# A change to a kernel

A Trainium2 kernel in Tile. Each change is traced through the code before it is run; then its result is given, and at the end why.

## The inputs

From the reference program:

~~~python
D_MODEL = 1024
BATCH = 1
SEQ = 256
DEPTH = 2
DEC_BATCH = 8
DEC_SEQ = 8
PAST_LEN = 2048
PAGE_SIZE = 128
N_MIXERS = 2
N_LRU = (DEPTH + 1) // 2
N_RWKV = DEPTH // 2
D_RNN = D_MODEL
LRU_BLOCKS = 4
LRU_BLOCK_W = D_RNN // LRU_BLOCKS
CONV_W = 4
RG_C = 8.0
HEAD_SIZE = 64
RWKV_HEADS = D_MODEL // HEAD_SIZE
D_DECAY_LORA = 64
D_AAA_LORA = 64
D_MV_LORA = 32
D_GATE_LORA = 160
D_FF = 2816
FFN_RES = 0.5
N_MOD = 9
NORM_EPS = 1e-6
GN_EPS = HEAD_SIZE * 1e-5
kernel_name = 'hybrid_rglru_rwkv7_adaln_macaron_step'
~~~

The reference program's inputs, by name, type and shape:

~~~text
x_prompt: float32 [1, 256, 1024]
x_sample: float32 [8, 8, 1024]
state_lru_h: float32 [1, 8, 1024]
state_lru_conv: float32 [1, 8, 3, 1024]
state_rwkv_shift: float32 [1, 8, 1024]
state_rwkv_wkv: float32 [1, 8, 16, 64, 64]
c_prompt: float32 [1, 1024]
c_sample: float32 [8, 1024]
ada_w: float32 [2, 1024, 9216]
ada_b: float32 [2, 9216]
ffn_w_in: float32 [2, 2, 1024, 5632]
ffn_w_out: float32 [2, 2, 2816, 1024]
lru_w_in: float32 [1, 1024, 2048]
lru_conv_w: float32 [1, 4, 1024]
lru_conv_b: float32 [1, 1024]
lru_gate_w: float32 [1, 4, 256, 512]
lru_gate_b: float32 [1, 4, 512]
lru_lambda: float32 [1, 1024]
lru_w_out: float32 [1, 1024, 1024]
rwkv_mu: float32 [1, 6, 1024]
rwkv_w_rkv: float32 [1, 3, 1024, 1024]
rwkv_w_o: float32 [1, 1024, 1024]
rwkv_w0: float32 [1, 1024]
rwkv_w1: float32 [1, 1024, 64]
rwkv_w2: float32 [1, 64, 1024]
rwkv_a0: float32 [1, 1024]
rwkv_a1: float32 [1, 1024, 64]
rwkv_a2: float32 [1, 64, 1024]
rwkv_v0: float32 [0, 1024]
rwkv_v1: float32 [0, 1024, 32]
rwkv_v2: float32 [0, 32, 1024]
rwkv_g1: float32 [1, 1024, 160]
rwkv_g2: float32 [1, 160, 1024]
rwkv_k_k: float32 [1, 1024]
rwkv_k_a: float32 [1, 1024]
rwkv_r_k: float32 [1, 16, 64]
rwkv_ln_w: float32 [1, 1024]
rwkv_ln_b: float32 [1, 1024]
final_gain: float32 [1024]
~~~

## The kernel

This version passes the check below. Parts that the changes do not touch are left out, as marked.

~~~python
from contextlib import ExitStack
import numpy as np
import concourse.bass as bass
import concourse.tile as tile
from concourse import mybir
from concourse._compat import with_exitstack
F32 = mybir.dt.float32
F32R = mybir.dt.float32r
AF = mybir.ActivationFunctionType
ALU = mybir.AluOpType
PSUM = bass.MemoryType.PSUM
DRAM = bass.MemoryType.DRAM
D = 1024
NT = D // 128
TP, NB, TS = 256, 8, 8
T = TP + NB * TS
# ... lines 17 to 23 left out
DECAY = float(np.exp(-0.5))
# ... lines 25 to 73 left out
def trunk_kernel(ctx: ExitStack, tc: tile.TileContext, I: dict, O: dict, upto=99):
    nc = tc.nc
    const = ctx.enter_context(tc.tile_pool(name="const", bufs=1))
    big = ctx.enter_context(tc.tile_pool(name="big", bufs=1))
# ... lines 78 to 80 left out
    X = [big.tile([128, NT, T], F32, tag="x", name="x")]
# ... lines 82 to 86 left out
    eye = const.tile([128, 128], F32, name="eye")
# ... lines 88 to 93 left out
    def v(name, i):
        return vec[:, V[name], i:i + 1]
    def s3(ap):
        return ap.rearrange("p (b t) -> p b t", t=TS)
# ... lines 98 to 108 left out
    class Ada:
# ... lines 110 to 121 left out
        def finish(self):
# ... lines 123 to 129 left out
            dst = mod[:, m:m + 2].rearrange("p m (h c) b -> p (m h) c b", h=2)
            bias = adab[:, m:m + 2].rearrange("p m (h c u) -> p (m h) c u", h=2, u=1)
# ... lines 132 to 141 left out
    class Norm:
# ... lines 143 to 151 left out
        def scale(self, i):
# ... lines 153 to 169 left out
        def tile(self, i):
            if self.sc is not None:
                if i == 0:
                    self.shift_cols()
                self.scale(i)
            self.stats(i)
        def finish(self, psum, tag="ada"):
# ... lines 177 to 188 left out
    st = {}
    def item(blocks, fn):
        items.append((blocks, fn))
    def ada_items(p, halves=(0, 1)):
        out = []
        for k in range(NT):
            for h in halves:
                def fn(w, k=k, h=h):
                    if (k, h) == (0, halves[0]):
                        st["ada", p] = Ada(p, halves, stat, st["psum"])
                    st["ada", p].step(w[0], k, h)
                out.append(([(I["ada_w"][p, k, h], False, 1024)], fn))
        out.append(([], None))
        out.append(([], lambda w: st["ada", p].finish()))
        return out
# ... lines 204 to 211 left out
            ps = st["psum"] = es.enter_context(tc.tile_pool(name=f"ffps{l}{s}", bufs=1, space=PSUM))
# ... lines 213 to 265 left out
    def lru_items(nxt):
        out = []
        L = {}
        def seg(t):
            return t[:, 0:TP + 3], t[:, TP + 3:CW].rearrange("p (b t) -> p b t", t=TS + 3)
        def start(w):
            es = L["es"] = ExitStack()
            P = L["p"] = es.enter_context(tc.tile_pool(name="lru", bufs=1))
            L["t"] = es.enter_context(tc.tile_pool(name="lrut", bufs=2))
            st["psum"] = es.enter_context(tc.tile_pool(name="lrups", bufs=1, space=PSUM))
# ... lines 276 to 282 left out
                L[n] = P.tile([128, NT, T], dt, name="L" + n)
            st["norm"].finish(st["psum"])
        out.append(([], start))
        def rec(w, i):
# ... lines 287 to 302 left out
            for o, src, w_ in ((xc[:, 0:TP], p_, TP), (s3(xc[:, TP:T]), s_, TS)):
                sl = (lambda j: src[:, j:j + TP]) if w_ == TP else (lambda j: src[:, :, j:j + TS])
                nc.vector.tensor_scalar(o, sl(0), v("cw0", i), v("conv_b", i), op0=ALU.mult, op1=ALU.add)
                for j in (1, 2, 3):
                    nc.vector.scalar_tensor_tensor(out=o, in0=sl(j), scalar=v(f"cw{j}", i), in1=o, op0=ALU.mult, op1=ALU.add)
            nc.scalar.copy(out=L["xch"][:, i], in_=xc)
            nc.vector.tensor_tensor(out=L["xcl"][:, i], in0=xc, in1=L["xch"].bitcast(F32)[:, i], op=ALU.subtract)
            if i == NT - 1:
                nc.scalar.dma_start(out=O["conv"], in_=L["nconv"])
        for i in range(NT):
            out.append(([(I["lru_in"][NT + i], True, 1024)], lambda w, i=i: rec(w, i)))
        def gates(w, n):
            psum, tmp = st["psum"], L["t"]
            wh, wl = w[0]
            for s in range(2):
                i = 2 * n + s
                for g, dst, b in ((0, "r", "gb_r"), (1, "a", "gb_i")):
# ... lines 320 to 327 left out
                    nc.scalar.activation(out=L[dst][:, i], in_=ps[:, :T], func=AF.Sigmoid, bias=v(b, i))
                nc.vector.tensor_tensor(out=L["xc"][:, i], in0=L["xc"][:, i], in1=L["a"][:, i], op=ALU.mult)
        def recur(w, n):
# ... lines 331 to 333 left out
            for i in ii:
                a, r = L["a"][:, i], L["r"][:, i]
                nc.scalar.activation(out=a, in_=r, func=AF.Exp, scale=cls[:, i:i + 1])
                th[i] = tmp.tile([128, T], F32, tag="th", name="th")
                nc.scalar.activation(out=th[i], in_=r, func=AF.Tanh, scale=ncls[:, i:i + 1])
                sq = tmp.tile([128, T], F32, tag="sqa", name="sqa")
                nc.scalar.activation(out=sq, in_=a, func=AF.Square)
                nc.vector.scalar_tensor_tensor(out=th[i], in0=sq, scalar=1.0, in1=th[i], op0=ALU.add, op1=ALU.mult)
            for i in ii:
                nc.scalar.activation(out=th[i], in_=th[i], func=AF.Sqrt)
            for i in ii:
                a, u = L["a"][:, i], L["xc"][:, i]
                nc.vector.tensor_tensor(out=u, in0=u, in1=th[i], op=ALU.mult)
                a0, u0 = s3(a[:, TP:T])[:, :, 0], s3(u[:, TP:T])[:, :, 0]
                t = tmp.tile([128, NB], F32, tag="ah", name="ah")
                nc.vector.tensor_tensor(out=t, in0=a0, in1=L["h0"][:, i], op=ALU.mult)
                nc.vector.tensor_tensor(out=u0, in0=u0, in1=t, op=ALU.add)
                nc.vector.memset(a0, 0.0)
                hs = L["r"][:, i]
                nc.vector.tensor_tensor_scan(hs, a, u, 0.0, op0=ALU.mult, op1=ALU.add)
                nc.gpsimd.tensor_copy(out=L["nh"][:, i, 0:1], in_=hs[:, TP - 1:TP])
                nc.gpsimd.tensor_copy(out=L["nh"][:, i, 1:9], in_=s3(hs[:, TP:T])[:, :, TS - 1])
            if n == 3:
                nc.scalar.dma_start(out=O["lru_h"], in_=L["nh"])
        def gate(w, i):
# ... lines 359 to 362 left out
            nc.scalar.copy(out=sr, in_=ps[:, T:NC])
            g = L["gb"][:, i]
            nc.vector.tensor_tensor(out=g, in0=ps[:, :T], in1=rstd, op=ALU.mult)
            nc.vector.tensor_tensor(out=s3(g[:, TP:T]), in0=s3(g[:, TP:T]), in1=bc(sr[:, 1:9]), op=ALU.add)
            nc.vector.tensor_scalar(g[:, 0:TP], g[:, 0:TP], sr[:, 0:1], None, op0=ALU.add)
        def mix(i0, i1):
# ... lines 369 to 371 left out
            for i in range(i0, i1):
                y = tmp.tile([128, T], F32, tag="y", name="y")
                nc.vector.tensor_tensor(out=y, in0=L["r"][:, i], in1=L["gb"][:, i], op=ALU.mult)
                nc.scalar.copy(out=L["yh"][:, i], in_=y)
                nc.vector.tensor_tensor(out=L["yl"][:, i], in0=y, in1=L["yh"].bitcast(F32)[:, i], op=ALU.subtract)
        for n in range(4):
            out.append(([(I["lru_gate"][n], True, 1024)], lambda w, n=n: gates(w, n)))
            out.append(([(I["lru_in"][2 * n], True, 1024)], lambda w, n=n: gate(w, 2 * n)))
            out.append(([], lambda w, n=n: recur(w, n)))
            out.append(([(I["lru_in"][2 * n + 1], True, 1024)], lambda w, n=n: gate(w, 2 * n + 1)))
# ... lines 382 to 385 left out
            ps = st["psum"].tile([128, 512], F32, tag="mm", bufs=5, name="po")
# ... lines 387 to 391 left out
        for m in range(NT):
            out.append(([(I["lru_out"][m], True, 1024)], lambda w, m=m: outm(w, m)))
        return out
    def final(w):
        es = ExitStack()
        ps = es.enter_context(tc.tile_pool(name="fps", bufs=1, space=PSUM))
# ... lines 398 to 400 left out
        for i in range(NT):
            nc.vector.scalar_tensor_tensor(out=y[:, i], in0=X[0][:, i], scalar=v("gain", i), in1=rstd, op0=ALU.mult, op1=ALU.mult)
            if i % 2:
                (nc.sync if i % 4 == 1 else nc.scalar).dma_start(out=O["y"][:, i - 1:i + 1], in_=y[:, i - 1:i + 1])
        es.close()
    def rwkv_items(nxt):
        out = []
        R = {}
        C5 = 5
        def it(fn, blocks=()):
            out.append((list(blocks), fn))
        def c5(ap):
            return ap.rearrange("p (c t) -> p c t", t=64)
        def start(w):
            st["adatag"] = "p7"
            es = R["es"] = ExitStack()
# ... lines 417 to 423 stand in the diff
            R["h"] = P.tile([128, NT, T], F32, tag="h", name="h")
            R["d"] = P.tile([128, NT, T], F32, tag="d", name="d")
            R["AR"] = P.tile([128, NT, C5, 2, 64], F32, name="AR")
            R["MS"] = P.tile([128, 16, 2, 64], F32, name="MS")
            R["bv"] = P.tile([128, NT, T], F32, name="bv")
            R["zwa"] = P.tile([128, 2, T], F32, name="zwa")
            R["sg"] = P.tile([128, 2, T], F32, name="sg")
            R["PC"] = P.tile([128, NT, 12], F32, name="PC")
            R["nd2"] = P.tile([64, NT, C5, 2], F32, name="nd2")
            R["nsh"] = P.tile([128, NT, 9], F32, name="nsh")
            R["gneps"] = P.tile([128, 1], F32, name="gneps")
            nc.gpsimd.memset(R["gneps"], GN_EPS)
            nc.gpsimd.memset(R["zwa"], 0.0)
# ... lines 437 to 442 stand in the diff
            h, d = R["h"][:, i], R["d"][:, i]
            sc, sh = mod[:, 13, i], mod[:, 12, i]
            nc.vector.tensor_tensor(out=h, in0=X[0][:, i], in1=rstd, op=ALU.mult)
            nc.scalar.activation(out=h[:, 0:TP], in_=h[:, 0:TP], func=AF.Identity, scale=sc[:, 0:1], bias=sh[:, 0:1])
            hs, ds = s3(h[:, TP:T]), s3(d[:, TP:T])
            nc.vector.tensor_tensor(out=hs, in0=hs, in1=bc(sc[:, 1:9]), op=ALU.mult)
            nc.vector.tensor_tensor(out=hs, in0=hs, in1=bc(sh[:, 1:9]), op=ALU.add)
            nc.vector.tensor_tensor(out=d[:, 1:TP], in0=h[:, 0:TP - 1], in1=h[:, 1:TP], op=ALU.subtract)
            nc.gpsimd.tensor_scalar(d[:, 0:1], h[:, 0:1], -1.0, None, op0=ALU.mult)
            nc.gpsimd.tensor_tensor(out=ds[:, :, 1:], in0=hs[:, :, 0:TS - 1], in1=hs[:, :, 1:], op=ALU.subtract)
            nc.gpsimd.tensor_tensor(out=ds[:, :, 0], in0=R["shift"][:, i], in1=hs[:, :, 0], op=ALU.subtract)
            nc.gpsimd.tensor_copy(out=R["nsh"][:, i, 0:1], in_=h[:, TP - 1:TP])
            nc.gpsimd.tensor_copy(out=R["nsh"][:, i, 1:9], in_=hs[:, :, TS - 1])
            if i == NT - 1:
                nc.scalar.dma_start(out=O["shift"], in_=R["nsh"])
                R["xd"] = R["dram"].tile([128, NT, T], F32, name="x_dram")
                nc.scalar.dma_start(out=R["xd"], in_=X[0])
        def xm(j, i, o):
            nc.vector.scalar_tensor_tensor(out=o, in0=R["d"][:, i], scalar=v(f"mu{j}", i), in1=R["h"][:, i],
                                           op0=ALU.mult, op1=ALU.add)
        def part(i, j, o):
            t = R["tp"].tile([128, T], F32, tag="xm", bufs=4, name="xm")
            xm(j, i, t)
            nc.scalar.copy(out=o[0][:, i], in_=t)
            nc.vector.tensor_tensor(out=o[1][:, i], in0=t, in1=o[0].bitcast(F32)[:, i], op=ALU.subtract)
        def pair(*at):
            return tuple(pool.tile([128, NT, T], F32R, tag=n, name="xm" + n) for pool, n in at)
        def lora_start(w):
            R["xm", 1] = pair((big, "xh"), (big, "xl"))
            R["lw"] = R["p"].tile([128, NT, 288], F32, tag="MPb", name="lw")
            nc.scalar.dma_start(out=R["lw"], in_=I["lora1"])
        it(lora_start)
        def lora(w, i):
            if i == 0:
                R["ps_l"] = [st["psum"].tile([128, 512], F32, tag=f"p{n}", name="ps_l") for n in (2, 3, 4)]
            pw, pa, pb = R["ps_l"]
            lw = R["lw"][:, i]
            kw = dict(start=(i == 0), stop=(i == NT - 1))
            for j, o, c0, c1 in ((3, pw[0:64], 0, 64), (4, pw[64:128], 64, 128), (5, pa, 128, 256), (5, pb[0:32], 256, 288)):
                if c0 < 256:
# ... lines 483 to 489 stand in the diff
                nc.scalar.activation(out=R["sg"][:, 0], in_=pa[:, :T], func=AF.Sigmoid)
                nc.scalar.activation(out=R["sg"][0:32, 1], in_=pb[0:32, :T], func=AF.Sigmoid)
# ... lines 492 to 498 stand in the diff
            it(fn, bl)
        def proj(w, j, i):
            ps = st["psum"].tile([128, 512], F32, tag=f"p{i % 2}", name="ps_p")
            mm3(ps, T, w[0], R["xm", j], 0, NT, True, True)
            return ps
        def proj_rk(w, j, i):
            ps = proj(w, j, i)
            nc.scalar.copy(out=R["AR"][:, i, :, 1 - j, :], in_=c5(ps[:, :T]))
        def part_r(w, i):
            if i == 0:
                R["xm", 0] = pair((big, "x"), (R["p"], "MPb"))
            part(i, 0, R["xm", 0])
        def part_v(w, i):
            if i == 0:
                R["xm", 2] = pair((big, "xh"), (big, "xl"))
            part(i, 2, R["xm", 2])
        def prep_start(w):
            P, tp = R["p"], R["tp"]
            R["Dp"] = [tp.tile([128, C5, 2, 2, 64], F32, name=f"Dp{b}") for b in range(2)]
            for t in R["Dp"]:
                nc.gpsimd.memset(t[64:128, :, 0], 0.0)
                nc.gpsimd.memset(t[0:64, :, 1], 0.0)
            R["MP"] = {0: P.tile([128, 32, 2, 64], F32, tag="MPa", name="MP")}
            R["Dt"] = {}
            R["Mp"] = R["dram"].tile([64, 64, 64], F32, name="Mp")
            R["Ms"] = R["dram"].tile([16, 64, 64], F32, name="Ms")
        def mp(m):
            return R["MP"][m // 32][:, m % 32]
        def prep(w, i):
            tp, psum = R["tp"], st["psum"]
            AR = R["AR"][:, i]
            if i % 4 == 0:
                R["Dt"][i // 4] = R["p"].tile([128, 4, C5, 128], F32, tag="hd"[i // 4], name="Dt")
            if i == 4:
                R["MP"][1] = R["p"].tile([128, 32, 2, 64], F32, tag="MPb", name="MP")
            MP, MS = R["MP"][i // 4][:, 8 * (i % 4):8 * (i % 4) + 8], R["MS"][:, 2 * i:2 * i + 2]
            k, r = AR[:, :, 0, :], AR[:, :, 1, :]
            Dp = R["Dp"][i % 2]
            w2a2 = w[0]
            zw = psum.tile([128, 512], F32, tag="p2", name="zw")
            nc.tensor.matmul(zw[:, :T], w2a2[:, :128], R["zwa"][:, 0], start=True, stop=True)
            za = psum.tile([128, 512], F32, tag="p3", name="za")
            nc.tensor.matmul(za[:, :T], w2a2[:, :128], R["zwa"][:, 1], start=True, stop=True)
            L = tp.tile([128, T], F32, tag="L", bufs=1, name="L")
# ... lines 543 to 554 stand in the diff
            Ps = Pd[:, 260:].rearrange("p (b t) -> p b t", t=9)
            nc.gpsimd.memset(Pp[:, :, 0], 1.0)
# ... lines 557 to 578 stand in the diff
            for c in range(C5):
                nc.tensor.matmul(pn[0:64, c * 64:c * 64 + 64], sq[:, c * 64:c * 64 + 64], R["sel"], start=True, stop=True)
            pb = psum.tile([128, 512], F32, tag="p3", name="pb")
            nc.tensor.matmul(pb[:, :T], R["bones"], pr, start=True, stop=True)
            nc.scalar.copy(out=R["bv"][:, i], in_=pb[:, :T])
            nd2 = R["nd2"][:, i]
            nc.vector.tensor_scalar(nd2, c5(pn[0:64, :T])[:, :, 0:2], 1e-24, -2.0, op0=ALU.max, op1=ALU.mult)
            nc.vector.reciprocal(out=nd2, in_=nd2)
            for n, (c0, c1) in enumerate(((0, 2), (2, 4), (4, 5))):
                g = psum.tile([128, 2, 2, 128], F32, tag=f"p{4 + n % 2}", name="g")
                for c in range(c0, c1):
                    for h in range(2):
                        nc.tensor.matmul(g[:, c - c0, h], Dp[:, c, h].rearrange("p e t -> p (e t)"),
                                         AR[:, c].rearrange("p e t -> p (e t)"), start=True, stop=True)
                m = R["mask"][:, 0 if n < 2 else 1]
                nn = 2 * (c1 - c0)
                o = MP[:, 4 * n:4 * n + 4] if n < 2 else MS
                nc.vector.tensor_tensor(out=o.rearrange("p m e t -> p m (e t)"),
# ... lines 597 to 615 stand in the diff
            if i < NT:
                it(lambda w, i=i: proj_rk(w, 0, i), [(I["rkv"][0, i], True, 1024)])
            for k in range(2 * i, 2 * i + 2):
                if k < NT:
                    it(lambda w, k=k: part_v(w, k))
            if i:
                it(lambda w, i=i - 1: prep(w, i), [(I["w2a2"][i - 1], False, 128)])
        def solve(N, X, tm, n):
            Xf = X.rearrange("p s t -> p (s t)")
            nc.gpsimd.memset(Xf, 0.0)
            nc.gpsimd.memset(Xf[:, 0:n * n:n + 1], 1.0)
            for q in range(n - 1, 0, -1):
                t = tm.rearrange("p s t -> p (s t)")[:, 0:q * (n - q)].rearrange("p (s t) -> p s t", t=n - q)
                nc.vector.tensor_tensor(out=t, in0=N[:, 0:q, q:q + 1].to_broadcast([128, q, n - q]),
                                        in1=X[:, q:q + 1, q:n].to_broadcast([128, q, n - q]), op=ALU.mult)
                nc.vector.tensor_tensor(out=X[:, 0:q, q:n], in0=X[:, 0:q, q:n], in1=t, op=ALU.add)
        def diag(d, n, b):
            return d[:, n * b:n * b + n, n * b:n * b + n]
# ... lines 634 to 640 stand in the diff
            ti = R["ti"] = es.enter_context(tc.tile_pool(name="inv", bufs=1))
            N = ti.tile([128, 8, 8], F32, name="Ns")
            X = ti.tile([128, 8, 8], F32, name="Xs")
            tm = ti.tile([128, 8, 8], F32, name="ts")
            for b in range(NB):
                (nc.sync if b % 2 else nc.scalar).dma_start(out=N[16 * b:16 * b + 16], in_=diag(R["Ms"], TS, b))
            solve(N, X, tm, 8)
            for b in range(NB):
                (nc.sync if b % 2 else nc.scalar).dma_start(out=diag(R["Ms"], TS, b), in_=X[16 * b:16 * b + 16])
            nc.sync.dma_start(out=R["MS"][0:64, :, 0], in_=R["Ms"].rearrange("m s t -> s m t"))
        def invert_p(w):
            ti = R["ti"]
            N = ti.tile([128, 32, 32], F32, tag="N", name="N")
            X = ti.tile([128, 32, 32], F32, tag="X", name="X")
# ... lines 655 to 667 stand in the diff
            R["X0T"] = [ti.tile([32, 32, 32], F32, tag=n, name="X0T") for n in ("N", "tm")]
            R["XD"] = ti.tile([128, 2, 16, 32], F32, tag="X", name="XD")
            for e in range(2):
                nc.scalar.dma_start(out=R["X0T"][e], in_=R["xt"][32 * e:32 * e + 32].rearrange("m s t -> s m t"))
            for q in range(4):
                nc.sync.dma_start(out=R["XD"][32 * q:32 * q + 32, 0], in_=xd[1, 16 * q:16 * q + 16].rearrange("m s t -> s m t"))
            for b in range(2):
                s = slice(32 * b, 32 * b + 32)
                for a in range(2):
                    (nc.sync if b else nc.scalar).dma_start(out=R["MP"][a][s, :, 0, s],
                                                            in_=xd[b, 32 * a:32 * a + 32].rearrange("m s t -> s m t"))
        it(invert_s)
        it(invert_p)
        def vproj_all(w, i):
            ps = proj(w, 2, i)
            nc.scalar.copy(out=R["v"][:, i], in_=ps[:, :T])
        def v_start(w):
            R["v"] = big.tile([128, NT, T], F32, tag="x", name="v")
        def v_tok(w, i):
# ... lines 687 to 695 stand in the diff
                for c in range(c0, c1):
                    nc.tensor.matmul(vt[64:128, c - c0], vv[:, c * 64:c * 64 + 64], eye, start=True, stop=True)
                nc.scalar.copy(out=uv[:, c0:c1].rearrange("p c h v -> p c (h v)"), in_=vt[64:128, 0:c1 - c0])
            nc.vector.tensor_tensor(out=R["bv"][:, i], in0=R["bv"][:, i], in1=vv, op=ALU.mult)
# ... lines 700 to 712 stand in the diff
            y = psum.tile([128, 16, 32], F32, tag="p3", name="x01")
            for j in range(16):
                for q in range(4):
                    m = 16 * q + j
                    nc.tensor.matmul(z[32 * q:32 * q + 32, j], mp(m)[0:32, 0, 32:64], R["X0T"][m // 32][:, m % 32],
                                     start=True, stop=True)
            zs = R["XD"][:, 1]
            nc.vector.tensor_copy(out=zs, in_=z)
            for j in range(16):
                for q in range(4):
                    s = slice(32 * q, 32 * q + 32)
                    nc.tensor.matmul(y[s, j], zs[s, j], R["XD"][s, 0, j], start=True, stop=True)
            for q in range(4):
                nc.vector.tensor_copy(out=R["MP"][q // 2][0:32, 16 * (q % 2):16 * (q % 2) + 16, 0, 32:64], in_=y[32 * q:32 * q + 32])
        def reload(w):
            X[0] = big.tile([128, NT, T], F32, tag="x", name="x")
            nc.scalar.dma_start(out=X[0], in_=R["xd"])
# ... lines 730 to 736 stand in the diff
            nc.scalar.copy(out=uv[0:64, 0:4], in_=ps[0:64])
            nc.gpsimd.memset(R["MP"][i // 4][64:128, 8 * (i % 4):8 * (i % 4) + 8, 0], 0.0)
        for i in range(NT):
            it(lambda w, i=i: w0(w, i))
        def uvd(i):
            return R["UV"][i // 4][:, i % 4], R["Dt"][i // 4][:, i % 4]
        def smp(w, i):
            tp, psum = R["sp"], st["psum"]
            AR, M = R["AR"][:, i, 4], R["MS"][:, 2 * i:2 * i + 2]
            uv, dt = uvd(i)
            S0 = w[0].rearrange("p (b h v) -> p b h v", b=NB, h=2)
            ars = tp.tile([128, 4, 2, 16], F32, tag="ars", bufs=2, name="ars")
            nc.scalar.copy(out=ars.rearrange("p b e t -> p e b t"), in_=AR.rearrange("p e (b t) -> p e b t", t=16))
# ... lines 750 to 752 left out
            for b in range(NB):
                q, r = b // 4, 32 * (b % 4)
                nc.tensor.matmul(p1[r:r + 32, q], ars[:, b // 2].rearrange("p e t -> p (e t)"), S0[:, b].rearrange("p h v -> p (h v)"), start=True, stop=True)
            w1 = tp.tile([128, 2, 128], F32, tag="w1", bufs=2, name="w1")
            nc.scalar.copy(out=w1, in_=p1)
            for q in range(2):
                nc.tensor.matmul(pw[0:64].rearrange("p h v -> p (h v)"), R["exa"][:, q], w1[:, q], start=(q == 0), stop=False)
# ... lines 760 to 762 left out
            nc.scalar.copy(out=uv[0:64, 4], in_=pw[0:64])
            for h in range(2):
                nc.tensor.matmul(pu[0:64, h], M[:, h, 0], uv[:, 4, h], start=True, stop=True)
            nd = R["nd2"][:, i, 4].rearrange("p (h u) -> p h u", u=1).to_broadcast([64, 2, 64])
            nc.vector.tensor_tensor(out=uv[0:64, 4], in0=pu[0:64], in1=nd, op=ALU.mult)
            for h in range(2):
                o = py[64 * h:64 * h + 64]
                for q in range(2):
                    nc.tensor.matmul(o, w1[:, q, 64 * h:64 * h + 64], R["exr"][:, q], start=(q == 0), stop=False)
                nc.tensor.matmul(o, uv[:, 4, h], M[:, h, 1], start=False, stop=True)
            nc.scalar.copy(out=AR[:, 1], in_=py)
            pst = psum.tile([128, NB, 64], F32, tag="p6", name="pss")
            for h in range(2):
                s = slice(64 * h, 64 * h + 64)
                um = tp.tile([128, NB, 64], F32, tag="um", bufs=2, name="um")
                (nc.gpsimd if h else nc.vector).tensor_tensor(out=um, in0=uv[:, 4, h:h + 1].to_broadcast([128, NB, 64]),
                                        in1=R["tokm"].rearrange("p (b u) -> p b u", u=1).to_broadcast([128, NB, 64]), op=ALU.mult)
                nc.tensor.matmul(pst[s].rearrange("p b v -> p (b v)"), dt[:, 4, s], um.rearrange("p b v -> p (b v)"), start=True, stop=True)
            so = tp.tile([128, NB, 64], F32, tag="so", bufs=2, name="so")
            for h in range(2):
                s = slice(64 * h, 64 * h + 64)
                nc.vector.tensor_tensor(out=so[s], in0=pst[s], in1=S0[s, :, h], op=ALU.add)
            pc = R["PC"][:, i, 4:12].rearrange("p (b u) -> p b u", u=1).to_broadcast([128, NB, 64])
            nc.gpsimd.tensor_tensor(out=so, in0=so, in1=pc, op=ALU.mult)
            nc.sync.dma_start(out=O["wkv_s"][:, i], in_=so)
        it(back)
        it(double)
        def chunk_start(w):
            R["es_inv"].close()
# ... lines 792 to 797 stand in the diff
        it(chunk_start)
        def ch_w(w, c, g):
            AR, S = R["AR"], R["S"][c % 2]
            ps = st["psum"].tile([128, 4, 128], F32, tag=f"p{g}", name="pw")
            for j in range(4):
                i = 4 * g + j
                nc.tensor.matmul(ps[0:64, j], AR[:, i, c, 0], S[:, i].rearrange("p h v -> p (h v)"), start=True, stop=True)
            u = R["UV"][g][0:64, :, c].rearrange("p i h v -> p i (h v)")
            nc.vector.tensor_tensor(out=u, in0=ps[0:64], in1=u, op=ALU.add)
        def ch_u(w, c, g):
            ps = st["psum"].tile([128, 4, 2, 64], F32, tag=f"p{g}", name="pu")
            for j in range(4):
                i = 4 * g + j
                uv, _ = uvd(i)
                for h in range(2):
                    nc.tensor.matmul(ps[0:64, j, h], mp(8 * i + 2 * c + h)[:, 0], uv[:, c, h], start=True, stop=True)
# ... lines 814 to 835 stand in the diff
                R["py"] = st["psum"].tile([128, NT, 64], F32, tag="p2", name="py")
            ps = R["py"]
            for j in range(4):
                i = 4 * g + j
                uv, _ = uvd(i)
                for h in range(2):
                    o = ps[64 * h:64 * h + 64, i]
                    if c:
                        nc.tensor.matmul(o, S[:, i, h], AR[:, i, c, 1], start=True, stop=False)
                    nc.tensor.matmul(o, uv[:, c, h], mp(8 * i + 2 * c + h)[:, 1], start=(c == 0), stop=True)
            if g == 1:
                nc.scalar.copy(out=AR[:, :, c, 1], in_=ps)
        def gn(w, c):
            tp, Y = R["tc"], R["AR"][:, :, c, 1]
# ... lines 850 to 874 stand in the diff
            R["tc"] = R["es_ch"].enter_context(tc.tile_pool(name="cmb", bufs=1))
            R["zh"] = R["p"].tile([128, NT, T], F32R, tag="h", name="zh")
            R["zl"] = R["p"].tile([128, NT, T], F32R, tag="d", name="zl")
        it(wkv_out)
        def comb(w, i):
            tp = R["tc"]
            pg = st["psum"].tile([128, 512], F32, tag=f"p{i % 2}", name="pg2")
            for e in range(2):
                nc.tensor.matmul(pg[:, :T], w[0][:, 128 * e:128 * e + 128], R["sg"][:, e], start=(e == 0), stop=(e == 1))
            z = tp.tile([128, T], F32, tag="z", bufs=2, name="z")
            nc.vector.scalar_tensor_tensor(out=c5(z), in0=R["AR"][:, i, :, 1], scalar=v("ln_w", i), in1=c5(R["bv"][:, i]),
                                           op0=ALU.mult, op1=ALU.add)
            nc.vector.scalar_tensor_tensor(out=z, in0=z, scalar=v("ln_b", i), in1=pg[:, :T], op0=ALU.add, op1=ALU.mult)
            nc.scalar.copy(out=R["zh"][:, i], in_=z)
            nc.vector.tensor_tensor(out=R["zl"][:, i], in0=z, in1=R["zh"].bitcast(F32)[:, i], op=ALU.subtract)
        for i in range(NT):
            it(lambda w, i=i: comb(w, i), [(I["g2"][i], False, 256)])
# ... lines 892 to 894 left out
            ps = st["psum"].tile([128, 512], F32, tag=f"p{2 + m % 4}", name="po")
# ... lines 896 to 902 left out
        for m in range(NT):
            it(lambda w, m=m: outm(w, m), [(I["wo"][m], True, 1024)])
        return out
    def interleave(a, fill, lo, hi):
        out, n = [], 0
        for j, it in enumerate(a):
            out.append(it)
# ... lines 910 to 913 left out
    def load(w):
        es = st["es0"] = ExitStack()
        st["psum"] = es.enter_context(tc.tile_pool(name="ps0", bufs=1, space=PSUM))
        nc.scalar.dma_start(out=sct, in_=I["c"])
        nc.scalar.dma_start(out=eye, in_=I["eye"])
        nc.scalar.dma_start(out=adab, in_=I["ada_b"])
        nc.scalar.dma_start(out=X[0], in_=I["x"])
        nc.scalar.dma_start(out=vec, in_=I["vec"])
# ... lines 922 to 925 left out
    def lam(w):
# ... lines 927 to 931 left out
        nc.scalar.activation(out=e, in_=ab, func=AF.Exp, scale=-1.0)
        nc.vector.tensor_scalar(s, e, 2.0, None, op0=ALU.add)
        nc.vector.reciprocal(out=s, in_=s)
        nc.vector.tensor_tensor(out=s, in0=s, in1=e, op=ALU.mult)
        nc.vector.tensor_tensor(out=q, in0=s, in1=s, op=ALU.mult)
        nc.vector.tensor_scalar(e, q, 1.0 / 17, 1.0 / 15, op0=ALU.mult, op1=ALU.add)
        for c in (13, 11, 9, 7, 5, 3, 1):
            nc.vector.tensor_tensor(out=e, in0=e, in1=q, op=ALU.mult)
            nc.vector.tensor_scalar(e, e, 1.0 / c, None, op0=ALU.add)
        nc.vector.tensor_tensor(out=e, in0=e, in1=s, op=ALU.mult)
        nc.vector.tensor_scalar(neg, neg, 0.0, None, op0=ALU.max)
        nc.vector.scalar_tensor_tensor(out=neg, in0=e, scalar=2.0, in1=neg, op0=ALU.mult, op1=ALU.add)
# ... lines 944 to 947 left out
    def scale0(w):
        n = st["norm"]
        for i in range(NT):
            n.scale(i)
# ... lines 952 to 959 left out
    a0, a1 = ada_items(0, (1,)), ada_items(0, (0,))
# ... lines 961 to 968 left out
    items.extend(interleave(a, ada_items(1) + ada_items(2), 2, 40))
    items.extend(b)
    lru = lru_items(lambda: Norm(7, 6))
    items.extend(interleave(lru, ada_items(3) + ada_items(4) + ada_items(5), 1, 30))
# ... lines 973 to 975 left out
    if upto > 0:
        a, b = ffn_items(1, 0, 11, lambda: Norm())
        items.extend(interleave(a, ada_items(6), 2, 40))
# ... lines 979 to 984 left out
    def dump(w):
        nc.sync.dma_start(out=O["x"], in_=X[0])
    if "x" in O:
        item([], dump)
    blocks = [b for bl, _ in items for b in bl]
    W = Weights(nc, rawp, N_RAW, splp, N_SPLIT, blocks)
    if True:
        for bl, fn in items:
            if fn is not None:
                fn(W.take(len(bl)))
            W.drop(len(bl))
def lay_inputs(i):
    A = {k: np.asarray(v) for k, v in i.items()}
    c = np.ascontiguousarray
    def feat(a):
        return c(a.reshape(a.shape[0], NT, 128).transpose(2, 1, 0))
    def blocks(w):
        k, m = w.shape
        return w.reshape(k // 128, 128, m // 128, 128).transpose(2, 1, 0, 3).reshape(m // 128, 128, k)
    R = {}
    R["x"] = feat(np.concatenate([A["x_prompt"][0], A["x_sample"].reshape(NB * TS, D)]))
    cc = np.concatenate([A["c_prompt"], A["c_sample"], np.zeros((32 - 9, D), np.float32)])
    R["c"] = feat(cc)
    w = np.concatenate([A["ada_w"][0], A["ada_w"][1]], axis=1)
    R["ada_w"] = c(w.reshape(NT, 128, 9, 2, 1024).transpose(2, 0, 3, 1, 4))
    R["ada_b"] = c(A["ada_b"].reshape(18, NT, 128).transpose(2, 0, 1))
    R["ffn_in"] = c(np.stack([np.stack([blocks(A["ffn_w_in"][l, s]) for s in range(2)]) for l in range(2)]))
    R["ffn_out"] = c(np.stack([np.stack([blocks(A["ffn_w_out"][l, s]) for s in range(2)]) for l in range(2)]))
# ... lines 1013 to 1021 left out
    R["vec"] = c(np.stack(vecs).reshape(len(VECS), NT, 128).transpose(2, 0, 1))
    R["lru_h"] = feat(A["state_lru_h"][0])
    R["lru_conv"] = c(A["state_lru_conv"][0].reshape(NB, 3, NT, 128).transpose(3, 2, 0, 1))
    R["eye"] = np.eye(128, dtype=np.float32)
    R["rkv"] = c(np.stack([blocks(A["rwkv_w_rkv"][0, j]) for j in range(3)]))
    R["wo"] = c(blocks(A["rwkv_w_o"][0]))
    R["lora1"] = c(np.concatenate([A["rwkv_w1"][0], A["rwkv_a1"][0], A["rwkv_g1"][0]], 1).reshape(NT, 128, 288).transpose(1, 0, 2))
    R["w2a2"] = c(np.concatenate([A["rwkv_w2"][0], A["rwkv_a2"][0]], 0).reshape(128, NT, 128).transpose(1, 0, 2))
    g2 = np.concatenate([A["rwkv_g2"][0], np.zeros((96, D), np.float32)], 0)
    R["g2"] = c(g2.reshape(2, 128, NT, 128).transpose(2, 1, 0, 3).reshape(NT, 128, 256))
    R["shift"] = feat(A["state_rwkv_shift"][0])
    wkv = np.zeros((NT, 2, 64, NB, 2, 64), np.float32)
    for h in range(2):
        wkv[:, h, :, :, h] = A["state_rwkv_wkv"][0].reshape(NB, NT, 2, 64, 64)[:, :, h].transpose(1, 3, 0, 2)
# ... lines 1036 to 1038 left out
def constants():
    f = np.float32
    s, t = np.arange(64)[:, None], np.arange(64)[None]
    same = s // TS == t // TS
    m = np.stack([np.concatenate([(s < t) & q, (s <= t) & q], 1) for q in (np.ones((64, 64), bool), same)], 1)
    R = {"mask": np.concatenate([m, m], 0).astype(f)}
# ... lines 1045 to 1050 stand in the diff
    R["tokm"] = (p[:, None] % 64 // TS == np.arange(NB)[None]).astype(f)
    ex = np.zeros((2, 128, 2, 64), f)
    for e in range(2):
        for b in range(NB):
            for k in range(TS):
                ex[e, 32 * (b % 4) + 16 * e + TS * (b % 2) + k, b // 4, TS * b + k] = 1
    R["exa"], R["exr"] = ex[0], ex[1]
    return R
OUTS = {"y": [128, NT, T], "lru_h": [128, NT, 9], "conv": [128, NT, 9, 3], "shift": [128, NT, 9],
        "wkv_p": [128, NT, 64], "wkv_s": [128, NT, NB, 64]}
def kernel(**inputs):
# ... lines 1062 to 1065 left out
    for name, a in lay_inputs(inputs).items():
        arrays[f"in_{name}"] = a
        ins[name] = nc.dram_tensor(f"in_{name}", a.shape, mybir.dt.from_np(a.dtype), kind="ExternalInput").ap()
    for name, shape in OUTS.items():
        outs[name] = nc.dram_tensor(f"out_{name}", shape, F32, kind="ExternalOutput").ap()
# ... lines 1071 to 1073 left out
    got = {name: np.asarray(r[f"out_{name}"]) for name in OUTS}
    def rows(a):
        return a.transpose(2, 1, 0).reshape(a.shape[2], D)
    y, h, sh = rows(got["y"]), rows(got["lru_h"]), rows(got["shift"])
    cv = got["conv"].transpose(2, 3, 1, 0).reshape(9, 3, D)
    wp = got["wkv_p"].reshape(2, 64, NT, 64).transpose(2, 0, 3, 1).reshape(1, 1, 16, 64, 64)
    ws = got["wkv_s"].reshape(2, 64, NT, NB, 64).transpose(3, 2, 0, 4, 1).reshape(1, NB, 16, 64, 64)
    out = (y[:TP].reshape(1, TP, D), y[TP:].reshape(NB, TS, D), h[:1][None], cv[:1][None], sh[:1][None], wp,
           h[1:][None], cv[1:][None], sh[1:][None], ws)
    return tuple(np.ascontiguousarray(o) for o in out)
~~~

## The check

Each version is built for the chip and then run in the instruction-level simulator with its race detector on. The run must end, and the outputs must be finite and agree with the reference within bounds. A version can fail by a data race, a semaphore race, a deadlock, NaN or inf, wrong values, a read of memory that it has not written, or a refusal by the build. The simulator fills memory that was never written with NaN and refuses most reads of bytes that still belong to an earlier tile. Tile gives a tile its slot at its first write; tiles of one tag take their slots in the order in which the code first writes them, while other ready work may be reordered; a deadlock over slots is found when the kernel is built. The race detector takes semaphore waits and drains, with what follows from them, as order. Queue order serves between TensorE's matmuls and transposes, except in the row-tile case below; on another engine it does not order a compute instruction's write after an earlier compute instruction's read, whatever the distance. It also counts as data races, when nothing orders them, two engines on one PSUM bank and 32-partition quadrant, reads included; two matmuls from different row tiles of one tiling mode into one bank and quadrant; and two Pool instructions in which different Q7 cores both read or both write the same 16 partitions, the cores being counted from each operand's start partition. A wait on an engine's compute instruction covers its earlier compute instructions. Most reads of SBUF or PSUM bytes last written under another tensor's name are refused, padding included.

## Change 1, to the kernel above

~~~diff
--- before.py
+++ after.py
@@ -417,7 +417,7 @@
             P = R["p"] = es.enter_context(tc.tile_pool(name="rw", bufs=1))
             R["dram"] = es.enter_context(tc.tile_pool(name="rwd", bufs=1, space=DRAM))
             st["psum"] = es.enter_context(tc.tile_pool(name="rwps", bufs=1, space=PSUM))
-            for n, sh in (("mask", [128, 2, 128]), ("bones", [128, 128]), ("sel", [128, 64]), ("reset", [128, T]),
+            for n, sh in (("mask", [128, 2, 128]), ("bones", [128, 128]), ("sel", [128, 64]),
                           ("shift", [128, NT, NB])):
                 R[n] = P.tile(sh, F32, name="c_" + n)
                 nc.scalar.dma_start(out=R[n], in_=I[n])
@@ -437,6 +437,8 @@
             nc.gpsimd.memset(R["sg"], 0.0)
             R["es_prep"] = ExitStack()
             R["tp"] = R["es_prep"].enter_context(tc.tile_pool(name="prep", bufs=1))
+            R["reset"] = R["tp"].tile([128, T], F32, name="c_reset")
+            nc.scalar.dma_start(out=R["reset"], in_=I["reset"])
             st["norm"].finish(st["psum"], "p0")
         it(start)
         def hd(w, i):
@@ -483,7 +485,6 @@
                     t = R["tp"].tile([128, T], F32, tag="xm", bufs=4, name="xm")
                     xm(j, i, t)
                 nc.tensor.matmul(o[:, :T], lw[:, c0:c1], t, **kw)
-            part(i, 1, R["xm", 1])
             if i == NT - 1:
                 nc.scalar.activation(out=R["zwa"][0:64, 0], in_=pw[0:64, :T], func=AF.Tanh)
                 nc.scalar.copy(out=R["zwa"][64:128, 1], in_=pw[64:128, :T])
@@ -492,7 +493,7 @@
         ada7 = ada_items(7)
         for i in range(NT):
             it(lambda w, i=i: hd(w, i))
-            it(lambda w, i=i: lora(w, i))
+            it(lambda w, i=i: part(i, 1, R["xm", 1]))
             for bl, fn in ada7[2 * i:2 * i + 2]:
                 it(fn, bl)
         for bl, fn in ada7[16:]:
@@ -543,12 +544,12 @@
             a = tp.tile([128, T], F32, tag="a", bufs=1, name="a")
             nc.scalar.activation(out=L, in_=zw[:, :T], func=AF.Tanh, scale=0.5, bias=hv[:, 0, i:i + 1])
             nc.scalar.activation(out=a, in_=za[:, :T], func=AF.Tanh, scale=0.5, bias=hv[:, 1, i:i + 1])
-            nc.vector.tensor_scalar(L, L, 0.5, 0.5, op0=ALU.mult, op1=ALU.add)
+            nc.scalar.activation(out=L, in_=L, func=AF.Copy, scale=0.5, bias=0.5)
             nc.vector.tensor_tensor_scan(L, R["reset"], L, 0.0, op0=ALU.mult, op1=ALU.add)
-            kk = tp.tile([128, 2, T], F32, tag="kk", bufs=1, name="kk")
-            ap = tp.tile([128, 2, T], F32, tag="ap", bufs=1, name="ap")
+            kk = tp.tile([128, C5, 2, 64], F32, tag="kk", bufs=1, name="kk")
+            ap = tp.tile([128, C5, 2, 64], F32, tag="ap", bufs=1, name="ap")
             sq = tp.tile([128, T], F32, tag="sq", bufs=1, name="sqk")
-            nc.scalar.activation(out=c5(kk[:, 0]), in_=k, func=AF.Copy, scale=v("k_k", i))
+            nc.scalar.activation(out=kk[:, :, 0], in_=k, func=AF.Copy, scale=v("k_k", i))
             nc.scalar.activation(out=c5(sq), in_=k, func=AF.Square, scale=v("k_k", i))
             Pd = tp.tile([128, 4 * 65 + NB * 9], F32, tag="Pd", bufs=1, name="Pd")
             Pp = Pd[:, 0:260].rearrange("p (c t) -> p c t", t=65)
@@ -557,22 +558,21 @@
             nc.gpsimd.memset(Ps[:, :, 0], 1.0)
             nc.scalar.activation(out=Pp[:, :, 1:], in_=c5(L[:, 0:TP]), func=AF.Exp, scale=-DECAY)
             nc.scalar.activation(out=Ps[:, :, 1:], in_=s3(L[:, TP:T]), func=AF.Exp, scale=-DECAY)
-            nc.scalar.activation(out=ap[:, 1], in_=L, func=AF.Exp, scale=DECAY)
+            nc.scalar.activation(out=ap[:, :, 1], in_=c5(L), func=AF.Exp, scale=DECAY)
             nc.gpsimd.tensor_copy(out=R["PC"][:, i, 0:4], in_=Pp[:, :, 64])
             nc.gpsimd.tensor_copy(out=R["PC"][:, i, 4:12], in_=Ps[:, :, 8])
-            t = kk[:, 1]
+            t = tp.tile([128, T], F32, tag="xm", bufs=4, name="tk")
             nc.vector.tensor_scalar(t, a, 1.0, hv[:, 2, i:i + 1], op0=ALU.subtract, op1=ALU.mult)
-            nc.vector.scalar_tensor_tensor(out=c5(t), in0=c5(t), scalar=1.0, in1=k, op0=ALU.add, op1=ALU.mult)
-            nc.vector.scalar_tensor_tensor(out=ap[:, 0], in0=a, scalar=1.0, in1=ap[:, 1], op0=ALU.add, op1=ALU.mult)
+            nc.vector.scalar_tensor_tensor(out=kk[:, :, 1], in0=c5(t), scalar=1.0, in1=k, op0=ALU.add, op1=ALU.mult)
+            nc.vector.scalar_tensor_tensor(out=ap[:, :, 0], in0=c5(a), scalar=1.0, in1=ap[:, :, 1], op0=ALU.add, op1=ALU.mult)
             pr = tp.tile([128, T], F32, tag="L", bufs=1, name="pr")
-            nc.vector.scalar_tensor_tensor(out=c5(pr), in0=r, scalar=v("r_k", i), in1=c5(t), op0=ALU.mult, op1=ALU.mult)
+            nc.vector.scalar_tensor_tensor(out=c5(pr), in0=r, scalar=v("r_k", i), in1=kk[:, :, 1], op0=ALU.mult, op1=ALU.mult)
+            nc.vector.tensor_tensor(out=k[:, 0:4], in0=kk[:, 0:4, 0], in1=Pp[:, :, 0:64], op=ALU.mult)
+            nc.vector.tensor_tensor(out=s3(k[:, 4]), in0=s3(kk[:, 4, 0]), in1=Ps[:, :, 0:TS], op=ALU.mult)
+            nc.vector.tensor_tensor(out=kk, in0=kk, in1=ap, op=ALU.mult)
             for h in range(2):
                 s = slice(64 * h, 64 * h + 64)
-                nc.vector.tensor_tensor(out=Dp[s, :, h].rearrange("p c e t -> p e c t"),
-                                        in0=kk[s].rearrange("p e (c t) -> p e c t", t=64),
-                                        in1=ap[s].rearrange("p e (c t) -> p e c t", t=64), op=ALU.mult)
-            nc.vector.tensor_tensor(out=k[:, 0:4], in0=c5(kk[:, 0, 0:TP]), in1=Pp[:, :, 0:64], op=ALU.mult)
-            nc.vector.tensor_tensor(out=s3(k[:, 4]), in0=s3(kk[:, 0, TP:T]), in1=Ps[:, :, 0:TS], op=ALU.mult)
+                nc.scalar.copy(out=Dp[s, :, h], in_=kk[s])
             nc.vector.tensor_tensor(out=r[:, 0:4], in0=r[:, 0:4], in1=Pp[:, :, 1:], op=ALU.mult)
             nc.vector.tensor_tensor(out=s3(r[:, 4]), in0=s3(r[:, 4]), in1=Ps[:, :, 1:], op=ALU.mult)
             pn = psum.tile([128, 512], F32, tag="p2", name="pn")
@@ -597,19 +597,20 @@
                                         in0=g[:, 0:c1 - c0].rearrange("p c h t -> p (c h) t"),
                                         in1=m.rearrange("p (u t) -> p u t", u=1).to_broadcast([128, nn, 128]), op=ALU.mult)
             nd = nd2.rearrange("p c (h u) -> p (c h) u", u=1)
-            for o, d, n0, n1, dst in ((MP, R["Mp"], 0, 8, 8 * i), (MS, R["Ms"], 8, 10, 2 * i)):
-                ma = o[0:64, :, 0]
-                nc.vector.tensor_tensor(out=ma, in0=ma, in1=nd[:, n0:n1].to_broadcast([64, n1 - n0, 64]), op=ALU.mult)
-                nc.sync.dma_start(out=d[dst:dst + n1 - n0].rearrange("m s t -> s m t"), in_=ma)
+            ma = MS[0:64, :, 0]
+            nc.vector.tensor_tensor(out=ma, in0=ma, in1=nd[:, 8:10].to_broadcast([64, 2, 64]), op=ALU.mult)
+            for d, m, dst in ((R["Mp"], MP, 8 * i), (R["Ms"], MS, 2 * i)):
+                nc.sync.dma_start(out=d[dst:dst + m.shape[1]].rearrange("m s t -> s m t"), in_=m[0:64, :, 0])
             Dt = R["Dt"][i // 4][:, i % 4]
             for n, (c0, c1) in enumerate(((0, 4), (4, 5))):
                 dt = psum.tile([128, 4, 128], F32, tag=f"p{6 + n}", name="dt")
                 for c in range(c0, c1):
-                    for h in range(2):
-                        nc.tensor.matmul(dt[:, c - c0], Dp[:, c, h].rearrange("p e t -> p (e t)"), eye, start=(h == 0), stop=(h == 1))
+                    nc.tensor.matmul(dt[:, c - c0], kk[:, c].rearrange("p e t -> p (e t)"), eye, start=True, stop=True)
                 nc.scalar.copy(out=Dt[:, c0:c1], in_=dt[:, 0:c1 - c0])
         for i in range(NT):
             it(lambda w, i=i: proj_rk(w, 1, i), [(I["rkv"][1, i], True, 1024)])
+            it(lambda w, i=i: lora(w, i))
+        for i in range(NT):
             it(lambda w, i=i: part_r(w, i))
         it(prep_start)
         for i in range(NT + 1):
@@ -634,7 +635,7 @@
         def invert_s(w):
             R["es_prep"].close()
             tp = R["sp"] = R["es"].enter_context(tc.tile_pool(name="smp", bufs=1))
-            for n, sh in (("tokm", [128, NB]), ("exa", [128, 2, 64]), ("exr", [128, 2, 64])):
+            for n, sh in (("tokm", [128, NB]), ("selT", [128, 128]), ("exa", [128, 2, 64]), ("exr", [128, 2, 64])):
                 R[n] = tp.tile(sh, F32, name="c_" + n)
                 nc.scalar.dma_start(out=R[n], in_=I[n])
             es = R["es_inv"] = ExitStack()
@@ -655,13 +656,22 @@
             tm = ti.tile([128, 32, 32], F32, tag="tm", name="tm")
             for b in range(2):
                 nc.sync.dma_start(out=N[64 * b:64 * b + 64], in_=diag(R["Mp"], 32, b))
+            ndc = ti.tile([64, 64], F32, name="ndc")
+            nc.vector.tensor_copy(out=ndc.rearrange("p (i c h) -> p i c h", i=NT, c=4), in_=R["nd2"][:, :, 0:4])
+            pt = st["psum"].tile([128, 512], F32, tag="p2", name="pt")
+            ndt = ti.tile([128, 32], F32, name="ndt")
+            for b in range(2):
+                nc.tensor.matmul(pt[64 * b:64 * b + 64, 0:32], ndc, eye[0:64, 32 * b:32 * b + 32], start=True, stop=True)
+            nc.vector.tensor_copy(out=ndt, in_=pt[:, 0:32])
+            ndt = ndt.rearrange("p (s u) -> p s u", u=1)
+            nc.vector.tensor_tensor(out=N, in0=N, in1=ndt.to_broadcast([128, 32, 32]), op=ALU.mult)
             solve(N, X, tm, 32)
             xt = R["xt"] = R["dram"].tile([64, 32, 32], F32, name="xt_d")
             xd = R["xd2"] = R["dram"].tile([2, 64, 32, 32], F32, name="xd_d")
             for b in range(2):
                 (nc.sync if b else nc.scalar).dma_start(out=xd[b], in_=X[64 * b:64 * b + 64])
             XT = ti.tile([64, 32, 32], F32, tag="tm", name="XT")
-            nc.vector.tensor_copy(out=XT, in_=X[0:64].rearrange("p s t -> p t s"))
+            nc.vector.tensor_tensor(out=XT, in0=X[0:64].rearrange("p s t -> p t s"), in1=ndt[0:64].to_broadcast([64, 32, 32]), op=ALU.mult)
             nc.scalar.dma_start(out=xt, in_=XT)
         def back(w):
             ti, xd = R["ti"], R["xd2"]
@@ -687,9 +697,8 @@
             psum = st["psum"]
             if i == 0:
                 R["UV"] = [big.tile([128, 4, C5, 2, 64], F32, tag=n, name="UV") for n in ("xh", "xl")]
-                for u in R["UV"]:
-                    nc.gpsimd.memset(u[0:64], 0.0)
             vv = R["v"][:, i]
+            nc.gpsimd.memset(R["UV"][i // 4][0:64, i % 4], 0.0)
             uv = R["UV"][i // 4][64:128, i % 4]
             for n, (c0, c1) in enumerate(((0, 4), (4, 5))):
                 vt = psum.tile([128, 4, 128], F32, tag=f"p{2 + n}", name="vt")
@@ -700,13 +709,8 @@
         it(v_start)
         for i in range(NT):
             it(lambda w, i=i: vproj_all(w, i), [(I["rkv"][2, i], True, 1024)])
-        ada8 = ada_items(8)
         for i in range(NT):
             it(lambda w, i=i: v_tok(w, i))
-            for bl, fn in ada8[2 * i:2 * i + 2]:
-                it(fn, bl)
-        for bl, fn in ada8[16:]:
-            it(fn, bl)
         def double(w):
             psum = st["psum"]
             z = psum.tile([128, 16, 32], F32, tag="p2", name="z")
@@ -730,7 +734,7 @@
         it(reload)
         def w0(w, i):
             uv = R["UV"][i // 4][:, i % 4]
-            ps = st["psum"].tile([128, 4, 2, 64], F32, tag=f"p{4 + i % 2}", name="pw0")
+            ps = st["psum"].tile([128, 4, 2, 64], F32, tag=f"p{i % 2}", name="pw0")
             for c in range(4):
                 for h in range(2):
                     nc.tensor.matmul(ps[0:64, c, h], mp(8 * i + 2 * c + h)[:, 0], uv[:, c, h], start=True, stop=True)
@@ -792,6 +796,7 @@
             es = R["es_ch"] = ExitStack()
             tp = R["tc"] = es.enter_context(tc.tile_pool(name="chk", bufs=1))
             R["S"] = [tp.tile([128, NT, 2, 64], F32, name=f"S{b}") for b in range(2)]
+            R["Su"] = tp.tile([128, NT, 64], F32, name="Su")
             for s in R["S"]:
                 nc.gpsimd.memset(s[0:64, :, 1], 0.0)
                 nc.gpsimd.memset(s[64:128, :, 0], 0.0)
@@ -814,22 +819,22 @@
             nd = R["nd2"][:, 4 * g:4 * g + 4, c].rearrange("p i (h u) -> p i h u", u=1).to_broadcast([64, 4, 2, 64])
             nc.vector.tensor_tensor(out=R["UV"][g][0:64, :, c], in0=ps[0:64], in1=nd, op=ALU.mult)
         def ch_s(w, c, g):
-            S, Sn = R["S"][c % 2], R["S"][(c + 1) % 2]
+            Sn = R["S"][(c + 1) % 2]
             ps = st["psum"].tile([128, 4, 64], F32, tag=f"p{g}", name="pst")
             for j in range(4):
                 i = 4 * g + j
                 uv, dt = uvd(i)
                 for h in range(2):
                     nc.tensor.matmul(ps[64 * h:64 * h + 64, j], dt[:, c, 64 * h:64 * h + 64], uv[:, c, h], start=True, stop=True)
-            for h in range(2):
-                s = slice(64 * h, 64 * h + 64)
-                o = Sn[s, 4 * g:4 * g + 4, h]
-                pc = R["PC"][s, 4 * g:4 * g + 4, c:c + 1].to_broadcast([64, 4, 64])
-                if c:
-                    nc.vector.tensor_tensor(out=o, in0=ps[s], in1=S[s, 4 * g:4 * g + 4, h], op=ALU.add)
-                    nc.vector.tensor_tensor(out=o, in0=o, in1=pc, op=ALU.mult)
-                else:
-                    nc.vector.tensor_tensor(out=o, in0=ps[s], in1=pc, op=ALU.mult)
+            o = R["Su"][:, 4 * g:4 * g + 4]
+            pc = R["PC"][:, 4 * g:4 * g + 4, c:c + 1].to_broadcast([128, 4, 64])
+            if c:
+                nc.vector.tensor_tensor(out=o, in0=ps, in1=o, op=ALU.add)
+            nc.vector.tensor_tensor(out=o, in0=o if c else ps, in1=pc, op=ALU.mult)
+            if c < 3:
+                for h in range(2):
+                    s = slice(64 * h, 64 * h + 64)
+                    nc.scalar.copy(out=Sn[s, 4 * g:4 * g + 4, h], in_=o[s])
         def ch_y(w, c, g):
             AR, S = R["AR"], R["S"][c % 2]
             if g == 0:
@@ -850,25 +855,33 @@
             pm = st["psum"].tile([128, NT, 64], F32, tag="p3", name="pm")
             nc.tensor.matmul(pm, R["bones"], Y, start=True, stop=True)
             nc.vector.scalar_tensor_tensor(out=Y, in0=pm, scalar=-1.0 / 64, in1=Y, op0=ALU.mult, op1=ALU.add)
-            t = tp.tile([128, NT, 64], F32, tag="gn", bufs=2, name="gn")
+            t = tp.tile([128, NT, 64], F32, tag="gn", bufs=1, name="gn")
             nc.scalar.activation(out=t, in_=Y, func=AF.Square)
-            pv = st["psum"].tile([128, NT, 64], F32, tag="p3", name="pv")
-            nc.tensor.matmul(pv, R["bones"], t, start=True, stop=True)
-            nc.scalar.activation(out=t, in_=pv, func=AF.Sqrt, scale=1.0 / 64, bias=R["gneps"])
-            nc.vector.reciprocal(out=t, in_=t)
-            nc.vector.tensor_tensor(out=Y, in0=Y, in1=t, op=ALU.mult)
+            pv = st["psum"].tile([128, 2, 64], F32, tag="p3", name="pv")
+            for j in range(4):
+                nc.tensor.matmul(pv[32 * j:32 * j + 32], R["sel"][:, 0:32], t[:, 2 * j:2 * j + 2], start=True, stop=True)
+            rs = tp.tile([128, 2, 64], F32, tag="gnr", bufs=2, name="gnr")
+            nc.scalar.activation(out=rs, in_=pv, func=AF.Sqrt, scale=1.0 / 64, bias=R["gneps"])
+            nc.vector.reciprocal(out=rs, in_=rs)
+            pr = st["psum"].tile([128, NT, 64], F32, tag="p3", name="pr")
+            for j in range(4):
+                nc.tensor.matmul(pr[:, 2 * j:2 * j + 2], R["selT"][32 * j:32 * j + 32], rs[32 * j:32 * j + 32], start=True, stop=True)
+            nc.vector.tensor_tensor(out=Y, in0=pr, in1=Y, op=ALU.mult)
         for c in range(4):
             for f in (ch_w, ch_u, ch_s, ch_y)[(c == 0):]:
                 for g in range(2):
                     it(lambda w, f=f, c=c, g=g: f(w, c, g))
             it(lambda w, c=c: gn(w, c))
+        ada8 = ada_items(8)
         for i in range(NT):
             it(lambda w, i=i: smp(w, i), [(I["wkv"][i], False, 1024)])
+            if i >= 4:
+                for bl, fn in ada8[4 * (i - 4):4 * (i - 3)]:
+                    it(fn, bl)
+        for bl, fn in ada8[16:]:
+            it(fn, bl)
         def wkv_out(w):
-            S = R["S"][0]
-            for h in range(2):
-                s = slice(64 * h, 64 * h + 64)
-                nc.scalar.dma_start(out=O["wkv_p"][s], in_=S[s, :, h])
+            nc.scalar.dma_start(out=O["wkv_p"], in_=R["Su"])
             gn(w, 4)
             R["es_ch"].close()
             R["es_ch"] = ExitStack()
@@ -1045,6 +1058,7 @@
     p = np.arange(128)
     R["bones"] = (p[:, None] // 64 == p[None] // 64).astype(f)
     R["sel"] = (p[:, None] // 64 == np.arange(64)[None]).astype(f)
+    R["selT"] = (p[:, None] % 32 == p[None] // 64).astype(f)
     n = np.arange(T)
     first = np.where(n < TP, n % 64 == 0, (n - TP) % TS == 0)
     R["reset"] = np.ascontiguousarray(np.broadcast_to((~first).astype(f), (128, T)))
~~~

### Trace

1. Hunks in order.
- `reset` moves from pool `rw` to `prep`.
- `part(i, 1, ...)` leaves `lora`; `lora` items move beside `proj_rk(w, 1, i)`; `part_r` gets its own loop.
- `prep`: the affine on `L` goes to ScalarE; `kk`, `ap` become [128, 5, 2, 64]; `t` is a new tile of tag `xm`; `kk *= ap` in place; `Dp` is filled by ScalarE copies; only `MS` is scaled by `nd`; `dt` takes one matmul from `kk`.
- `invert_s` loads `selT` into pool `smp`.
- `invert_p`: new `ndc`, `pt` (tag p2), `ndt`; `N` and `XT` are scaled by `ndt`.
- `v_tok`: memset of `UV` per i; `ada8` moves among the `smp` items.
- `w0`: tags p4/p5 become p0/p1.
- New `Su`; `ch_s` accumulates there and copies to `Sn` for c < 3.
- `gn`: `t` has bufs=1; `pv` is [128, 2, 64]; new `rs`; new `pr` (tag p3) with four matmuls.
- `wkv_out` stores `Su`; constant `selT`.

2. `reset`. It is written by its DMA in `start` and read only by the scan in `prep`. `R["es_prep"].close()` comes in `invert_s`, after `prep(7)`. The tile lives long enough.

3. Reordered items. `part(i, 1)` reads `h[:, i]`, `d[:, i]`, written by `hd(i)` just before. `proj_rk(w, 1, i)` uses p0/p1; `lora` holds p2, p3, p4 for i = 0..7. Can tag `MPb` or `x` form a cycle? `part_r(0)` first writes `MPb` while `lw` owns it, and `lw` is last read in `lora(7)`. `lora` takes `xm` slots whose earlier holders are `part(i, 1)` or `lora` tiles, all earlier in code than `part_r`. Tag `x`: `X[0]` is released after `dma_start(out=R["xd"], in_=X[0])` in `hd(7)`. No cycle shows.

4. `prep` values. `kk[:, :, 0]` = k·k_k. `kk[:, :, 1]` = (t+1)·k. `ap[:, :, 0]` = (a+1)·`ap[:, :, 1]`. Are the unscaled values read before `kk *= ap`? `pr` reads `kk[:, :, 1]`, and the two writes of `k` read `kk[..., 0]`; all three stand above `tensor_tensor(out=kk, in0=kk, in1=ap)`. `k` is overwritten only after its read for `kk[:, :, 1]`. `Dp[s, :, h]` has layout [64, c, e, t], the same as `kk[s]`. Old `dt` summed two half-zero blocks: h=0 gave partitions 0..63, h=1 gave 64..127. Their sum equals `kk[:, c]`, so the single matmul yields the same product. The activation with `func=AF.Copy, scale=0.5, bias=0.5` computes func(scale·in + bias) = 0.5·L + 0.5, with both as immediates; the Trainium skill does not say whether Copy is refused with a bias.

5. Deferred `nd` scaling. `ndc[s, m]` with m = 8i + 2c + h matches the `Mp` index. For b = 0 the matmul gives `pt[m, s]` = `ndc[s, m]`, s = 0..31; for b = 1, `pt[64 + m, s]` = `ndc[32 + s, m]`. `N[64b + m, s, t]` is diagonal block b, so row s gets its factor. Both matmuls read partitions 0..63, one row tile, and write quadrants 0–1 and 2–3. Is the off-diagonal block `mp(m)[0:32, 0, 32:64]` left unscaled? `z[a, b]` = Σ_s M01[s, a]·X0T[s, b], with `X0T[s, m, t]` = `XT[m, s, t]`. `XT` is now multiplied by `ndt[m, s]` on its dim 1, the contracted index, which restores the factor. `w0` uses partitions 64..127 against a zeroed `uv[0:64]`, and the diagonal blocks are overwritten by `back`. Values hold.

6. `v_tok` and `w0`. `UV[i // 4][0:64, i % 4]` is zeroed for i = 0..7, covering both tiles before `w0(i)` reads them. p0/p1 in `w0` follow the `vproj_all` tiles, each released by its copy into `v`.

7. `Su`. At c = 0 `o` = ps·pc is the first write; g = 0 covers i 0..3 and g = 1 covers 4..7. c = 1, 2, 3 add then scale. The copies feed `S[1]`, `S[0]`, `S[1]` for c = 1, 2, 3; at c = 3 none is needed. `ps[64h + k, j]` puts head h on partitions 64h onward, the layout that `O["wkv_p"][s]` had. Each vector op has at most one PSUM input.

8. `ada8`. Slices 0:4, 4:8, 8:12, 12:16 and 16: cover all 18 items in order. The tag comes from `adatag` = "p7". The bodies of `Ada` and the PSUM tiles of `smp` at lines 750 to 752 are left out.

9. `gn`, the `pv` matmuls. For j = 0..3: lhsT `sel[:, 0:32]` has K = 128 from partition 0, and the output is `pv[32j:32j + 32]`. These are column tiles of one row position, each in its own quadrant. Rows 0, 1 of each quadrant hold the head sums; rows 2..31 hold 0, so `rs` is 1/sqrt(GN_EPS) there, finite. `selT[p, q]` is 1 only for p % 32 == q // 64, so `pr[q, 2j + u]` = `rs[32j + q // 64, u]`. The arithmetic is right. `pm`, `pv`, `pr` pass the p3 slot in turn, each read before the next is written.

10. `gn`, the `pr` matmuls. `pr` is [128, 8, 64] fp32: 2048 bytes per partition, one bank.
- j = 0: lhsT and rhs on partitions 0..31; output columns 0..127, partitions 0..127.
- j = 1: operands on 32..63; columns 128..255, partitions 0..127.
- j = 2: operands on 64..95; columns 256..383.
- j = 3: operands on 96..127; columns 384..511.
The Trainium skill, "TensorE: Matmul & The Clock Gate", takes the row tile from the operands' start partition, so these are row tiles 0, 32, 64, 96, all K = 32, M = 128. Every one writes all four quadrants of the same bank. Does anything order them? All wait for `nc.vector.reciprocal(out=rs, in_=rs)` and the slot, and then nothing stands between them: no other engine touches `pr` until the last line. Tile gives two TensorE instructions queue order only, and the check excludes queue order across row tiles. The Trainium skill, "PSUM — Partial Sum Buffer", says two TensorE writes from different row tiles of one tiling mode into one bank and quadrant collide, and that software must synchronise them. Disjoint columns do not help.

11. Does the older loop `matmul(y[s, j], zs[s, j], R["XD"][s, 0, j])` contradict step 10? There row tile q writes only `y[32q:32q + 32]`, so different row tiles land in different quadrants. In `pr` the quadrants coincide, so the finding stands. It is met at `gn(w, 0)`, between j = 0 and j = 1.

12. Space. `rw` loses 1280 bytes; `chk` gains `Su` 2048 and `gnr` 2 × 512 and drops one `gn` slot of 2048; `inv` gains 256 + 128; `smp` gains 512. The total cannot be formed from the printed lines.

13. Weighing. Steps 2 to 9 close on printed lines for values, first writes and slots. A refusal at build time would come earlier, but no printed line establishes one. The four `pr` matmuls are unordered on every schedule and share bank and quadrants across row tiles. The forecast is a data race, a PSUM bank conflict at the first call of `gn`.

Verdict before the run: it fails with a data race (chance of passing: 6 in 100).

### Result

The version failed with a data race.

~~~text
PsumBankConflict: PSUM bank conflict (core 0): PE WRITE(pr_12022) and the earlier PE WRITE(pr_12022) both use PSUM bank 3, partitions 0-31, and nothing orders them: the earlier instruction is PE instruction #6932 and engine PE is only synchronized with PE instructions through #6907. PSUM collision: two Tensor Engine matmuls from different row tiles (stationary operands at SBUF partitions 0 and 32, tiling mode 32x128) write the same PSUM bank quadrant (partitions 0-127 and 0-127) without ordering. The PE array runs different row tiles of one tiling mode concurrently; on trn2 this is NRT error 1004 (PSUM_COLLISION) at 4 or more fp32 columns per matmul and silently wrong sums at 1-2 columns.
Prior Instruction I-12023 :  PE Matmult wait:S[DVE_49]>=1571 out=[dt.float32@pr_12022_set:[[512, 128], [1, 128]]] in=[dt.float32@gnr_12019_set:[[128, 32], [1, 128]], dt.float32@c_selT_11234_set:[[128, 32], [1, 128]]] start_tensor_calc=True stop_tensor_calc=True tile_size=(32, 128) tile_position=(0, 0) 
Current Instruction I-12024 :  PE Matmult out=[dt.float32@pr_12022_set+128:[[512, 128], [1, 128]]] in=[dt.float32@gnr_12019_set+4096:[[128, 32], [1, 128]], dt.float32@c_selT_11234_set+4096:[[128, 32], [1, 128]]] start_tensor_calc=True stop_tensor_calc=True tile_size=(32, 128) tile_position=(32, 0) 
~~~

## Trying a fix

Step 10 found this: the message's two writes of `pr_12022`, I-12023 and I-12024, are j = 0 and j = 1, row tiles 0 and 32, mode 32x128, in bank 3. Each multiplication must read its block before the next matmul; one p3 tile per j supplies that order.

~~~diff
--- before.py
+++ after.py
@@ -864,8 +864,8 @@
             nc.scalar.activation(out=rs, in_=pv, func=AF.Sqrt, scale=1.0 / 64, bias=R["gneps"])
             nc.vector.reciprocal(out=rs, in_=rs)
-            pr = st["psum"].tile([128, NT, 64], F32, tag="p3", name="pr")
             for j in range(4):
-                nc.tensor.matmul(pr[:, 2 * j:2 * j + 2], R["selT"][32 * j:32 * j + 32], rs[32 * j:32 * j + 32], start=True, stop=True)
-            nc.vector.tensor_tensor(out=Y, in0=pr, in1=Y, op=ALU.mult)
+                pr = st["psum"].tile([128, 2, 64], F32, tag="p3", name="pr")
+                nc.tensor.matmul(pr, R["selT"][32 * j:32 * j + 32], rs[32 * j:32 * j + 32], start=True, stop=True)
+                nc.vector.tensor_tensor(out=Y[:, 2 * j:2 * j + 2], in0=pr, in1=Y[:, 2 * j:2 * j + 2], op=ALU.mult)
         for c in range(4):
             for f in (ch_w, ch_u, ch_s, ch_y)[(c == 0):]:
~~~

Tag p3 has one slot, so each `pr` matmul waits for the VectorE read of the previous tile, which itself waited for the previous matmul. This orders the four row tiles, in all five calls of `gn`. The multiplications cover 2j and 2j + 1 for j = 0..3, all eight blocks. No SBUF or new PSUM tag is added. The risk left is a later fault in `smp` or the values, hidden by the early stop. Chance of passing: 87 in 100.

The patched version passed the check.

The run confirms order, build and values in the simulator; the patched version was not run on a chip. The patch cures the fault: the race is gone in the program itself. It gives up one whole-bank multiplication for four, each `pr` matmul after the first waiting on a VectorE read. "each `pr` matmul waits for the VectorE read" is false for j = 0, which follows ScalarE's read of `pv` and the reciprocal. "must read" names one cure; separate banks would also serve.

## Why change 1 failed

The deciding rule is that matmuls from different row tiles of one tiling mode must not write one bank and quadrant unordered, disjoint columns included. It comes from the check and from the Trainium skill, "PSUM — Partial Sum Buffer". Before the change, `nc.tensor.matmul(pv, R["bones"], t, ...)` contracted over all 128 partitions: one row tile, one matmul.

A chip would be harmed too: the skill gives error 1004 at 4 or more fp32 columns, and these matmuls write 128 (not run on a chip).

The trace in hindsight. Step 10 decided it, with the right cause; step 11 rightly cleared the older `y[s, j]` loop. The run confirms the pair j = 0 and j = 1; the call is likely `gn(w, 0)`, which the message does not name. The build went through, which settles step 4's doubt on `AF.Copy` with `bias=0.5`, step 3's slot cycles and step 12's space. The patched version keeps the lines of steps 4, 5 and 7, so their values stay within the bounds in the simulator. Step 8 rested on left-out lines: the bodies of `Ada` and the PSUM tiles of `smp`. Step 13's "Steps 2 to 9 close on printed lines" is therefore false for step 8. The pass showed no second fault there.

To carry over. When new matmuls slice their operands at different 32-partition starts, list the bank and quadrants that each one writes: different row tiles of one tiling mode sharing a bank and quadrant are not ordered by the TensorE queue, even on disjoint columns, so they need a wait or an explicit drain between them, or separate banks or quadrants, or one row tile.
